# A change to a kernel

A Trainium2 kernel in raw Bass. Each change is traced through the code before it is run; then its result is given, and at the end why.

## The inputs

From the reference program:

~~~python
D_MODEL = 1024
BATCH = 1
SEQ = 1024
DEPTH = 2
CHUNK = 64
N_MIXERS = 2
POOL_WINDOWS = (2, 4, 8, 16)
N_POOL_GROUPS = len(POOL_WINDOWS)
POOL_GROUP = D_MODEL // N_POOL_GROUPS
N_HEADS = 8
HEAD_DIM = D_MODEL // N_HEADS
CONV_WIDTH = 4
D_FF = 4 * D_MODEL
RMS_EPS = 1e-6
PROJ_WIDTH = 4 * D_MODEL + 2 * N_HEADS
N_POOL_LAYERS = (DEPTH + 1) // 2
N_MLSTM_LAYERS = DEPTH // 2
kernel_name = "hybrid_pool_mlstm_sandwich_trunk"
_drawn_inputs = setup_inputs
def setup_inputs(seed: int = 0) -> dict:
    key = jax.random.key(seed)
    ks = jax.random.split(key, 20)
    nrm = jax.random.normal
    f32 = jnp.float32
    x = nrm(ks[0], (BATCH, SEQ, D_MODEL), f32)
    mix_pre_g = 1.0 + 0.02 * nrm(ks[1], (DEPTH, D_MODEL), f32)
    mix_post_g = 1.0 + 0.02 * nrm(ks[2], (DEPTH, D_MODEL), f32)
    ffn_pre_g = 1.0 + 0.02 * nrm(ks[3], (DEPTH, D_MODEL), f32)
    ffn_post_g = 1.0 + 0.02 * nrm(ks[4], (DEPTH, D_MODEL), f32)
    pool_w = nrm(ks[5], (N_POOL_LAYERS, N_POOL_GROUPS, POOL_GROUP, POOL_GROUP), f32) * POOL_GROUP ** -0.5
    pool_b = 0.02 * nrm(ks[6], (N_POOL_LAYERS, D_MODEL), f32)
    pool_scale = 1.0 + 0.1 * nrm(ks[7], (N_POOL_LAYERS, D_MODEL), f32)
    mlstm_w_in = nrm(ks[8], (N_MLSTM_LAYERS, D_MODEL, PROJ_WIDTH), f32) * D_MODEL ** -0.5
    mlstm_conv_w = nrm(ks[9], (N_MLSTM_LAYERS, CONV_WIDTH, 2 * D_MODEL), f32) * CONV_WIDTH ** -0.5
    mlstm_conv_b = 0.02 * nrm(ks[10], (N_MLSTM_LAYERS, 2 * D_MODEL), f32)
    mlstm_i_bias = 0.1 * nrm(ks[11], (N_MLSTM_LAYERS, N_HEADS), f32)
    mlstm_f_bias = (jnp.linspace(3.0, 6.0, N_HEADS, dtype=f32)[None, :]
                    + 0.1 * nrm(ks[12], (N_MLSTM_LAYERS, N_HEADS), f32))
    mlstm_head_norm_w = 1.0 + 0.02 * nrm(ks[13], (N_MLSTM_LAYERS, D_MODEL), f32)
    mlstm_w_out = nrm(ks[14], (N_MLSTM_LAYERS, D_MODEL, D_MODEL), f32) * D_MODEL ** -0.5
    mlp_w1 = nrm(ks[15], (DEPTH, D_MODEL, D_FF), f32) * D_MODEL ** -0.5
    mlp_w2 = nrm(ks[16], (DEPTH, D_FF, D_MODEL), f32) * D_FF ** -0.5
    return {"x": x, "mix_pre_g": mix_pre_g, "mix_post_g": mix_post_g,
            "ffn_pre_g": ffn_pre_g, "ffn_post_g": ffn_post_g,
            "pool_w": pool_w, "pool_b": pool_b, "pool_scale": pool_scale,
            "mlstm_w_in": mlstm_w_in, "mlstm_conv_w": mlstm_conv_w, "mlstm_conv_b": mlstm_conv_b,
            "mlstm_i_bias": mlstm_i_bias, "mlstm_f_bias": mlstm_f_bias,
            "mlstm_head_norm_w": mlstm_head_norm_w, "mlstm_w_out": mlstm_w_out,
            "mlp_w1": mlp_w1, "mlp_w2": mlp_w2}
def setup_inputs(seed=0):
    import zlib
    import numpy as np
    out = dict(_drawn_inputs(seed))
    spreads = {}
    factors = {'mix_post_g': 2.89,
     'ffn_pre_g': 9.132,
     'ffn_post_g': 8.855,
     'mlstm_conv_b': 8.0,
     'mlstm_i_bias': 64.0,
     'mlstm_head_norm_w': 26.815}
    for name, (base, spread) in spreads.items():
        noise = np.random.default_rng([zlib.crc32(name.encode()), seed]).standard_normal(out[name].shape)
        drawn = base * np.exp(spread * noise) if base else spread * noise
        out[name] = __import__('jax').numpy.asarray(drawn.astype(out[name].dtype))
    for name, factor in factors.items():
        out[name] = (out[name] * factor).astype(out[name].dtype)
    return out
~~~

## The kernel

This version passes the check below. Parts that the changes do not touch are left out, as marked.

~~~python
from contextlib import ExitStack
import numpy as np
import concourse.bass as bass
from concourse import mybir
ALU = mybir.AluOpType
ACT = mybir.ActivationFunctionType
F32 = mybir.dt.float32
F32R = mybir.dt.float32r
RADD = bass.bass_isa.ReduceOp.add
P = 128
D = 1024
SEQ = 1024
HALVES = 2
T = SEQ // HALVES
KT = D // P
D_FF = 4 * D
HEADS = 8
HEAD_DIM = D // HEADS
TAPS = 4
LC = 128
CPH = T // LC
WINDOWS = (2, 4, 8, 16)
GROUP = D // len(WINDOWS)
HALO = 16
# ... lines 25 to 27 left out
BLK = 8 * P
FT = 4
W1_BLOCKS = FT
W2_BLOCKS = KT // 2
CHUNK_BLOCKS = W1_BLOCKS + W2_BLOCKS
CHUNKS = D_FF // (FT * P)
POOL_BLOCKS = 2
HEAD_BLOCKS = 4
GATE_ROW_F = 32
D_POOL = 0
# ... lines 38 to 43 left out
SPLIT = 2
BANKS = 4
STEPS = HALVES * HEADS
V_MIX_PRE, V_MIX_POST, V_FFN_PRE, V_FFN_POST = 0, 16, 32, 48
V_POOL_B, V_POOL_S = 64, 72
# ... lines 49 to 64 stand in the diff
    cuts = sorted({0, CHUNKS - 1, *marks, *last})
    out, at = [], 0
    for c in cuts:
        out.append((at, c + 1, marks.get(c)))
        at = c + 1
# ... lines 70 to 72 left out
def plan():
    p = {"block": {}, "dram": [], "group": {}, "evac": [], "block_end": []}
    evacs = {"dve": 0, "act": 0}
    def block(key, dram):
        p["block"][key] = len(p["dram"])
        p["dram"].append(dram)
    def group(key, engine):
        p["group"][key] = len(p["evac"])
        evacs[engine] += 1
# ... lines 82 to 93 stand in the diff
                block(("w1", layer, half, c, f), D_MLP[layer] + c * CHUNK_BLOCKS + f)
                group(("w1", layer, half, c, f), "act")
                block_ends()
            for b in range(W2_BLOCKS):
                block(("w2", layer, half, c, b), D_MLP[layer] + c * CHUNK_BLOCKS + W1_BLOCKS + b)
# ... lines 99 to 113 stand in the diff
        if heads_out(j) is not None:
            project_out(heads_out(j))
# ... lines 116 to 125 left out
    mlp(1, 1)
    return p
# ... lines 128 to 144 stand in the diff
    NB = len(DRAM)
    with ExitStack() as ctx:
        def sb(name, shape, dt=F32):
            return ctx.enter_context(nc.sbuf_tensor(name, shape, dt))
        def psum(name, shape):
            return ctx.enter_context(nc.psum_tensor(name, shape, F32))
        def sem(name):
            return ctx.enter_context(nc.semaphore(name))
        hn_hi = [sb(f"hn_hi{h}", [P, KT, T], F32R) for h in range(HALVES)]
        hn_lo = [sb(f"hn_lo{h}", [P, KT, T], F32R) for h in range(HALVES)]
# ... lines 155 to 160 left out
        vecs = sb("vecs", [P, VECS])
        consts = sb("consts", [P, CONSTS])
        ident = consts[:, C_IDENT:C_IDENT + P]
        mask = consts[:, C_MASK:C_MASK + T]
        eps = sb("eps", [P, 1])
        sq = sb("sq", [P, T])
        acc = sb("acc", [P, T])
# ... lines 168 to 170 left out
        step_t = sb("step_t", [P, T])
        relu_sq = sb("relu_sq", [P, T])
        ones = sb("ones", [P, P])
        pool_bs = sb("pool_bs", [P, KT])
        craw = sb("craw", [P, 2, HALO + T])
        taps = sb("taps", [P, 2 * HEADS, HALO])
        win = sb("win", [P, 2, HALO + T])
        qT = sb("qT", [P, 2, T])
        kT = sb("kT", [P, T])
        vT = sb("vT", [P, T])
        oT = sb("oT", [P, 2, T])
        mx_b = sb("mx_b", [P, 2, T])
        inter_b = sb("inter_b", [P, 2, T])
        qs = sb("qs", [P, T])
        kw = sb("kw", [P, T])
        v_tok = sb("v_tok", [P, CPH, HEAD_DIM + 1])
        prob = sb("prob", [P, T])
        hnorm = sb("hnorm", [P, T])
# ... lines 189 to 191 left out
        cols = sb("cols", [P, 2, CPH, P])
        small = sb("small", [P, 8, CPH])
# ... lines 194 to 207 stand in the diff
        hn0_part = sem("hn0_part_ready")
        hn0_hi = sem("hn0_high_ready")
        hn0_tiles = sem("hn0_tiles_ready")
        hidhi_ready = sem("hidden_high_ready")
        consts_set = sem("consts_set")
# ... lines 213 to 215 left out
        group_done = sem("group_done")
        evac_s = {"dve": sem("evac_dve"), "act": sem("evac_act")}
# ... lines 218 to 225 stand in the diff
        rstd_ready = sem("rstd_ready")
        xold_landed = {w: [sem(f"xold_landed_{w}{i}") for i in range(2)] for w in ("act", "pool")}
# ... lines 228 to 263 left out
        block = ctx.enter_context(nc.Block())
        CHAINS = [
# ... lines 266 to 275 left out
        LAST_GROUP = {
            ("pool", 0): ("pool", 0, 7), ("pool", 1): ("pool", 1, 7),
            ("mlp0", 0): ("w2", 0, 0, CHUNKS - 1, 7), ("mlp0", 1): ("w2", 0, 1, CHUNKS - 1, 7),
# ... lines 279 to 288 stand in the diff
            eng.wait_ge(evac_s[who], count + add)
        def hid_tile(layer, half, c):
# ... lines 291 to 295 left out
        def _(sp):
# ... lines 297 to 301 left out
            def loads(first, end):
                for n in range(first, end):
                    load(n, weights[DRAM[n]])
            def mlp(layer, half):
                for a, b, what in segments(layer, half):
                    n0 = BLOCK["w1", layer, half, a, 0]
                    if b - a > 1:
                        with sp.Fori(0, b - a) as i:
                            for k in range(CHUNK_BLOCKS):
                                at = i * CHUNK_BLOCKS + (DRAM[n0] + k)
                                load(n0 + k, weights[bass.ds(at, 1), :, :].rearrange("o p f -> (o p) f"),
# ... lines 313 to 320 stand in the diff
            loads(BLOCK["gate", 0], BLOCK["w1", 1, 0, 0, 0])
            mlp(1, 0)
            mlp(1, 1)
        @block.tensor
        def _(pe):
            def split_ready(n, add=0):
                pe.wait_ge(hi_ready, n + 1 + add)
                pe.wait_ge(lo_ready, n + 1 + add)
            def bank_free(g, i=0):
# ... lines 330 to 340 stand in the diff
                for k, t in enumerate(tiles):
                    if before:
                        before(k)
                    c = cols_of(k)
                    a, b = w_hi[:, slot, c:c + P], w_lo[:, slot, c:c + P]
                    nc.tensor.matmul(o, a, hi[:, t, :], start=(k == 0), stop=False)
# ... lines 347 to 363 stand in the diff
                    for d in range(2):
                        if ks[0] == 0:
                            bank_free(g0 + d, i)
# ... lines 367 to 375 left out
                        if k == FT - 1:
                            last.then_inc(group_done, 1)
# ... lines 378 to 383 left out
            def mlp(layer, half):
                first_of_all = (layer, half) == (0, 0)
                if not first_of_all:
                    pe.wait_ge(hn_ready, CHAIN["pool" if layer == 0 else "lstm", half] + 1)
                for a, b, what in segments(layer, half):
                    def chunk(i):
# ... lines 390 to 398 left out
                        second_product(n0 + W1_BLOCKS, g0 + W1_BLOCKS, hid_tile(layer, half, a), i)
                    if b - a > 1:
                        with pe.Fori(0, b - a) as i:
# ... lines 402 to 409 stand in the diff
                three_passes(GROUPS[key], n % SPLIT, lambda k: k * P, hn_hi[half], hn_lo[half], range(KT))
            def turn_gates(half):
# ... lines 412 to 414 left out
                for c in range(CPH):
                    last = nc.tensor.transpose(core[3][:, c * P:(c + 1) * P], rows[:, c * LC:(c + 1) * LC], ident)
                last.then_inc(gate_cols, 1)
# ... lines 418 to 455 left out
            def turn_back(j):
# ... lines 457 to 461 left out
                last.then_inc(hT_done, 1)
            def lstm():
                pe.wait_ge(vecs_in_s, 32)
                for j in range(STEPS + 1):
# ... lines 466 to 469 left out
                    if j < STEPS and j % HEADS == 0:
                        pe.wait_ge(hn_ready, CHAIN["mlp0", half] + 1)
                        project(("gate", half), BLOCK["gate", half], half)
                    for t, work in enumerate((turn, updates, numerators, turn_back)):
# ... lines 474 to 476 left out
                            turn_gates(half)
                        if j:
# ... lines 479 to 495 stand in the diff
                for o in outs:
                    ins = eng.scalar_tensor_tensor(out=o, in0=src, scalar=g, in1=rstd[:, :],
                                                   op0=ALU.mult, op1=ALU.mult)
                return ins
            steps.finish(eng.tensor_tensor(step_t[:, :], src, rstd[:, :], ALU.mult))
            for o in reversed(outs):
                ins = eng.tensor_scalar(o, step_t[:, :], g, 1.0, ALU.mult, ALU.mult)
            return ins
        def sum_of_squares(eng, steps, src, n):
            for k in range(KT):
                if k == 0:
                    steps.finish(eng.tensor_tensor(acc[:, :], src[:, k, :], src[:, k, :], ALU.mult))
                    continue
                steps.finish(eng.tensor_tensor(sq[:, :], src[:, k, :], src[:, k, :], ALU.mult))
                ins = eng.tensor_tensor(acc[:, :], acc[:, :], sq[:, :], ALU.add)
                if k < KT - 1:
                    steps.finish(ins)
            ins.then_inc(acc_ready, 1)
# ... lines 514 to 517 left out
        def xold_load(eng, chain, k):
            (_, half), _, _, source = CHAINS[chain]
            at = KT * chain + k
            if at >= 2:
                eng.wait_ge(xold_used, at - 1)
            src = x_in[half, k] if source == "input" else x_scratch[half, k]
            eng.dma_start(xold[:, at % 2, :], src).then_inc(xold_landed[by(chain)[0]][at % 2], 16)
        def xnew_store(eng, chain, k):
            (_, half), _, pre, _ = CHAINS[chain]
            eng.wait_ge(xnew_ready, KT * chain + k + 1)
            if pre is None:
# ... lines 529 to 535 stand in the diff
                xold_load(eng, chain, 0)
            for k in range(KT):
# ... lines 538 to 544 stand in the diff
                eng.wait_ge(xnew_ready, at + 1)
                eng.sem_inc(xold_used, 1)
                if dma:
                    xnew_store(eng, chain, k)
        def norm_parts(eng, steps, half, gain, n):
            eng.wait_ge(rstd_ready, n + 1)
# ... lines 551 to 559 left out
        def chain_end(eng, steps, chain):
            (_, half), _, pre, _ = CHAINS[chain]
            norm_parts(eng, steps, half, pre, NORM_PRE[chain])
# ... lines 563 to 580 stand in the diff
                key, _, pre, _ = CHAINS[chain]
                half = key[1]
# ... lines 583 to 586 left out
                if pre is not None:
                    total(NORM_PRE[chain])
                    chain_end(pool, steps, chain)
# ... lines 590 to 602 stand in the diff
        @block.scalar
        def _(act):
            steps = OwnSteps(act, act_own)
            def split_hi(n, add=0, landed=0):
                if n >= NB:
                    return
                act.wait_ge(raw_landed[n % RAW], 16 * (n // RAW + 1) + landed)
                if n >= SPLIT:
                    act.wait_ge(group_done, BLOCK_END[n - SPLIT] + add)
                nc.scalar.copy(w_hi[:, n % SPLIT, :], raw[:, n % RAW, :]).then_inc(hi_ready, 1)
            def root(n):
                src = tot
                if n in FOREGROUND:
                    act.wait_ge(sq_summed, KT * (FOREGROUND.index(n) + 1))
                    src = core[3]
# ... lines 618 to 624 stand in the diff
                    n0 = BLOCK["w1", layer, half, a, 0]
                    g0 = GROUPS["w1", layer, half, a, 0]
                    t0 = hid_tile(layer, half, a)
                    def chunk(i):
                        for k in range(CHUNK_BLOCKS):
# ... lines 630 to 632 left out
                            act.wait_ge(group_done, g0 + k + 1 + i * 12)
# ... lines 634 to 636 left out
                            nc.scalar.activation(r, bank[(g0 + k) % BANKS][:, :], ACT.Relu).then_inc(evac_s["act"], 1)
                            act.wait_ge(evac_s["act"], EVAC[g0 + k][1] + i * EVACS["act"])
                            nc.scalar.activation(hid_hi[:, k, :], r, ACT.Square).then_inc(hidhi_ready, 1)
                    if b - a > 1:
                        with act.Fori(0, b - a) as i:
# ... lines 642 to 650 stand in the diff
                t = [y[half][0:HEADS, i, :] for i in range(8)]
                act.wait_ge(gate_z, half + 1)
                steps.finish(nc.scalar.activation(t[2], t[1], ACT.Abs))
                steps.finish(nc.scalar.activation(t[3], t[2], ACT.Exp, scale=-1.0))
                nc.scalar.activation(t[4], t[3], ACT.Ln, bias=1.0).then_inc(gate_l, 1)
            def gate_weights(half):
# ... lines 657 to 662 left out
                nc.scalar.activation(rows[96:96 + HEADS, :], t[7], ACT.Exp, scale=-1.0).then_inc(gate_exp, 1)
# ... lines 664 to 743 left out
            def by_tokens(j):
# ... lines 745 to 752 left out
                last.then_inc(kw_ready, 1)
                nc.scalar.copy(v_tok[:, :, 0:HEAD_DIM],
                               core[1][:, :].rearrange("p (c d) -> p c d", c=CPH)).then_inc(vtok_ready, 1)
            def head_squares(j):
# ... lines 757 to 759 left out
                for c in range(CPH):
                    o = (c % 2) * (HEAD_DIM + 1)
                    last = nc.scalar.activation(hnorm[:, c * LC:(c + 1) * LC],
                                                core[2 + c // 2][:, o:o + HEAD_DIM], ACT.Square,
                                                accum_out=small[:, 0, c:c + 1])
                last.then_inc(ssq_ready, 1)
            def head_root(j):
                act.wait_ge(den_ready, j + 1)
                nc.scalar.activation(small[:, 6, :], small[:, 5, :], ACT.Sqrt, bias=eps[:, :],
                                     scale=1.0 / HEAD_DIM).then_inc(hstd_ready, 1)
# ... lines 770 to 817 stand in the diff
            mlp(1, 0)
            mlp(1, 1)
# ... lines 820 to 826 stand in the diff
            for k in range(KT):
                xnew_store(act, last, k)
                if k + 2 < KT:
                    xold_load(act, last, k + 2)
            act.wait_ge(out_stored["act"], 16 * KT)
# ... lines 832 to 838 stand in the diff
                dve.wait_ge(hi_ready, n + 1 + add_b)
                dve.tensor_tensor(w_lo[:, n % SPLIT, :], raw[:, n % RAW, :],
                                  w_hi[:, n % SPLIT, :].bitcast(F32), ALU.subtract).then_inc(lo_ready, 1)
# ... lines 842 to 893 stand in the diff
                        k = 2 * b + d
                        g = g0 + k
                        dve.wait_ge(group_done, g + 1 + add_g)
                        if first:
                            dve.tensor_copy(y[half][:, k, :], bank[g % BANKS][:, :]).then_inc(evac_s["dve"], 1)
# ... lines 899 to 916 stand in the diff
                            dve.wait_ge(evac_s["act"], EVAC[g0 + f][1] + i * EVACS["act"])
                            r = relu[f % 2][:, :]
                            if t0 + f:
                                dve.wait_ge(hid_ready, t0 + f + i * FT)
                            steps.finish(dve.tensor_tensor(relu_sq[:, :], r, r, ALU.mult))
# ... lines 922 to 929 stand in the diff
                            chunk(i)
# ... lines 931 to 938 stand in the diff
                t = [y[half][0:HEADS, i, :] for i in range(8)]
                g = GROUPS["gate", half]
                dve.wait_ge(group_done, g + 1)
# ... lines 942 to 944 left out
                dve.tensor_scalar(t[1], o[fr:fr + HEADS, :], vecs[fr:fr + HEADS, bi:bi + 1], None,
                                  ALU.add).then_inc(gate_z, 1)
                steps.finish(dve.tensor_scalar(t[0], o[0:HEADS, :], vecs[0:HEADS, bi:bi + 1], None, ALU.add))
                dve.wait_ge(gate_z, half + 1)
                dve.sem_inc(evac_s["dve"], 1)
# ... lines 950 to 1111 left out
            dve.memset(m_run[:, 0:1], 0.0)
            steps.finish(dve.memset(v_tok[:, :, HEAD_DIM:], 1.0))
# ... lines 1114 to 1136 stand in the diff
            dve.wait_ge(stored[who], 16 * KT)
            dve.sem_inc(hn_ready, 1)
# ... lines 1139 to 1143 left out
            last = len(CHAINS) - 1
            reciprocal_root(norms.pop(0))
            add_residual(dve, steps, last, False)
def kernel(x, mix_pre_g, mix_post_g, ffn_pre_g, ffn_post_g, pool_w, pool_b, pool_scale,
# ... lines 1148 to 1155 left out
        first = tiles_of(w1, KT, P)
# ... lines 1157 to 1169 left out
    outs = [tiles_of(w_out[0][g * FT * P:(g + 1) * FT * P], FT, 2 * P) for g in range(2)]
    stream = np.concatenate([pool_blocks, *mlp_blocks(w1[0], w2[0]), gate_block.reshape(1, P, BLK),
                             heads.reshape(-1, P, BLK), *outs, *mlp_blocks(w1[1], w2[1])])
# ... lines 1173 to 1178 left out
    biases[GATE_ROW_F:GATE_ROW_F + HEADS, 0] = np.asarray(mlstm_f_bias)[0]
    vectors = np.ascontiguousarray(np.concatenate([*columns, biases], axis=1))
# ... lines 1181 to 1192 stand in the diff
    build(nc, *args, out)
    result = run_bass_kernel_spmd(nc, [arrays], core_ids=[0]).results[0]["out_tiles"]
    return result.transpose(1, 2, 0, 3).reshape(1, D, SEQ).transpose(0, 2, 1)
~~~

## The check

Each version is built for the chip and then run in the instruction-level simulator with its race detector on. The run must end, and the outputs must be finite and agree with the reference within bounds. A version can fail by a data race, a semaphore race, a deadlock, NaN or inf, wrong values, a read of memory that it has not written, or a refusal by the build. The simulator fills memory that was never written with NaN and refuses most reads of bytes that still belong to an earlier tile.

## Change 1, to the kernel above

~~~diff
--- before.py
+++ after.py
@@ -49,16 +49,19 @@
 V_CONV_W, V_CONV_B = 80, 144
 V_HEAD_NORM, V_GATE_B = 160, 168
 VECS = 169
-C_IDENT, C_MASK, C_INV = 0, P, P + T
-CONSTS = P + T + len(WINDOWS) * HALO
+C_IDENT, C_MASK = 0, P
+CONSTS = P + T
+NW = len(WINDOWS)
+B_SELF, B_NEXT, B_FIRST = 0, NW * P, NW * (P + HALO)
+BANDS = NW * (P + 2 * HALO)
 MLP_INTERLUDES = {
-    (0, 0): {0: "norm", 1: None, 2: "pool", 3: "norm", 5: "norm"},
+    (0, 0): {0: "norm", 2: "norm"},
     (0, 1): {0: "norm", 2: "norm"},
     (1, 0): {0: "norm", 2: "norm"},
     (1, 1): {0: "norm"},
 }
 LSTM_NORM_STEPS = (2, 5, 11, 14)
-WINDOW_CHUNKS = (1, 2)
+SECOND_POOL = ("W3 W4 G0 G1 W5 W6 G2 G3 W7 G4 G5 S0 S1 S2 S3 S4 S5 G6 G7 S6 S7").split()
 def segments(layer, half):
     marks = MLP_INTERLUDES[layer, half]
     last = {CHUNKS - 2} if (layer, half) == (1, 1) else set()
@@ -82,12 +85,14 @@
         p["evac"].append((engine, evacs[engine]))
     def block_ends():
         p["block_end"].append(len(p["evac"]))
-    def pool(half):
+    def pool():
         for b in range(POOL_BLOCKS):
-            block(("pool", half, b), D_POOL + b)
-            for d in range(4):
-                group(("pool", half, 4 * b + d), "dve" if half else "act")
-            block_ends()
+            block(("pool", b), D_POOL + b)
+        for half in range(HALVES):
+            for d in range(KT):
+                group(("pool", half, d), "act")
+        for b in range(POOL_BLOCKS):
+            p["block_end"].append(KT + 4 * (b + 1))
     def mlp(layer, half):
         for c in range(CHUNKS):
             for f in range(W1_BLOCKS):
@@ -99,15 +104,13 @@
                 for d in range(2):
                     group(("w2", layer, half, c, 2 * b + d), "dve")
                 block_ends()
-            if MLP_INTERLUDES[layer, half].get(c) == "pool":
-                pool(1)
     def project_out(g):
         for b in range(W2_BLOCKS):
             block(("out", g, b), D_OUT + (g % 2) * W2_BLOCKS + b)
             for d in range(2):
                 group(("out", g, 2 * b + d), "dve")
             block_ends()
-    pool(0)
+    pool()
     mlp(0, 0)
     mlp(0, 1)
     for j in range(STEPS):
@@ -128,17 +131,21 @@
 class OwnSteps:
     def __init__(self, engine, sem):
         self.engine, self.sem, self.n, self.loop = engine, sem, 0, 0
-    def finish(self, ins):
+    def begin(self, ins):
         self.n += 1
         ins.then_inc(self.sem, 1)
-        self.engine.wait_ge(self.sem, self.n + self.loop)
+        return self.n
+    def end(self, n):
+        self.engine.wait_ge(self.sem, n + self.loop)
+    def finish(self, ins):
+        self.end(self.begin(ins))
     def repeat(self, i, per):
         self.loop = i * per
         self.start, self.per = self.n, per
     def repeated(self, times):
         assert self.n - self.start == self.per, (self.n - self.start, self.per)
         self.n, self.loop = self.start + self.per * times, 0
-def build(nc, x_in, weights, vecs_in, consts_in, out):
+def build(nc, x_in, x_tokens, weights, vecs_in, consts_in, bands_in, out):
     plan_ = plan()
     BLOCK, DRAM, GROUPS, EVAC, BLOCK_END = (
         plan_["block"], plan_["dram"], plan_["group"], plan_["evac"], plan_["block_end"])
@@ -194,14 +201,32 @@
         zrow = sb("zrow", [HEADS, LC])
         m_run = sb("m_run", [HEADS, STEPS])
         relu = [kw, prob]
-        parts = [sq, acc]
-        squares = [qs, vT, kT, oT[:, 0, :]]
+        parts = [inter_b[:, 0, :], inter_b[:, 1, :]]
+        squares = [qs[:, :], vT[:, :], kT[:, :], oT[:, 0, :], oT[:, 1, :], hnorm[:, :],
+                   craw[:, 0, 0:T], craw[:, 1, 0:T]]
+        token_sq = mx_b[:, :, :].rearrange("p a t -> p (a t)")
+        x_halo = qT[:, :, :].rearrange("p a t -> p (a t)")
+        ssq = sb("ssq", [P, 2, HALVES * CPH])
+        rs = sb("rs", [P, HALVES * CPH])
+        band_consts = cols[:, :, :, :].rearrange("p h c r -> p (h c r)")[:, 0:BANDS]
+        self_band = [kw[:, :], prob[:, :], sq[:, :], acc[:, :]]
+        next_band = [win[:, i // CPH, (i % CPH) * NW * HALO:(i % CPH + 1) * NW * HALO] for i in range(HALVES * CPH)]
+        def x_tok(half, c):
+            if half == 1 and c < 0:
+                return x_halo
+            return y[half][:, 2 * c:2 * c + 2, :].rearrange("p a t -> p (a t)")
         bank = [psum(f"bank{i}", [P, T]) for i in range(BANKS)]
         core = [psum(f"core{i}", [P, T]) for i in range(4)]
         x_scratch = nc.dram_tensor("x_scratch", [HALVES, KT, P, T], F32).ap()
         row_scratch = nc.dram_tensor("row_scratch", [HALVES, 2, HEADS, T], F32).ap()
         vecs_in_s = sem("vectors_landed")
-        x_in_s = [sem(f"x_in_landed{i}") for i in range(KT // 2 + 1)]
+        x_tok_s = [sem(f"x_tokens_landed{i}") for i in range(HALVES * CPH)]
+        bands_in_s = sem("band_constants_landed")
+        x_halo_s = sem("x_halo_landed")
+        tok_std = sem("token_roots_ready")
+        bands_ready = sem("bands_ready")
+        windows_done = sem("windows_done")
+        pooled_hi = sem("pooled_high_ready")
         bs_ready = sem("pool_bias_ready")
         sq_ready = sem("square_ready")
         sq_summed = sem("square_summed")
@@ -218,8 +243,6 @@
         hid_ready = sem("hidden_ready")
         hn_ready = sem("hn_ready")
         pooled_ready = sem("pooled_ready")
-        xn_ready = sem("normed_tile_ready")
-        xn_used = sem("normed_tile_used")
         acc_ready = sem("acc_ready")
         tot_ready = sem("total_ready")
         std_ready = sem("std_ready")
@@ -279,10 +302,11 @@
             ("lstm", 0): ("out", 1, 7), ("lstm", 1): ("out", 3, 7),
             ("mlp1", 0): ("w2", 1, 0, CHUNKS - 1, 7), ("mlp1", 1): ("w2", 1, 1, CHUNKS - 1, 7),
         }
-        NORM_FIRST = (0, 3)
-        NORM_POST = (1, 4, 6, 8, 10, 12, 14, 15)
-        NORM_PRE = (2, 5, 7, 9, 11, 13)
-        FOREGROUND = (0, 1, 2, 15)
+        NORM_POST = (0, 2, 4, 6, 8, 10, 12, 13)
+        NORM_PRE = (1, 3, 5, 7, 9, 11)
+        NORMS = 14
+        FOREGROUND = (0, 1, 13)
+        BACKGROUND = 2
         EVACS = {"act": W1_BLOCKS, "dve": KT}
         def evacuated(eng, key, add=0):
             who, count = EVAC[GROUPS[key]]
@@ -313,8 +337,6 @@
                                      i * CHUNK_BLOCKS)
                     else:
                         loads(n0, n0 + CHUNK_BLOCKS)
-                    if what == "pool":
-                        loads(BLOCK["pool", 1, 0], BLOCK["pool", 1, 0] + POOL_BLOCKS)
             loads(0, POOL_BLOCKS)
             mlp(0, 0)
             mlp(0, 1)
@@ -330,11 +352,11 @@
                 if g >= BANKS:
                     who, count = EVAC[g - BANKS]
                     pe.wait_ge(evac_s[who], count + i * EVACS[who])
-            def sum_squares(n):
-                for k in range(KT):
+            def sum_squares(n, tiles=range(KT)):
+                for k in tiles:
                     at = KT * FOREGROUND.index(n) + k
                     pe.wait_ge(sq_ready, at + 1)
-                    nc.tensor.matmul(core[3][:, :], ones[:, :], squares[at % 4][:, :],
+                    nc.tensor.matmul(core[3][:, :], ones[:, :], squares[k],
                                      start=(k == 0), stop=(k == KT - 1)).then_inc(sq_summed, 1)
             def three_passes(g, slot, cols_of, hi, lo, tiles, before=None):
                 n, o = len(tiles), bank[g % BANKS][:, :]
@@ -347,17 +369,32 @@
                     nc.tensor.matmul(o, a, lo[:, t, :], start=False, stop=False)
                     last = nc.tensor.matmul(o, b, hi[:, t, :], start=False, stop=(k == n - 1))
                 last.then_inc(group_done, 1)
-            def pool(half):
-                for b in range(POOL_BLOCKS):
-                    n = BLOCK["pool", half, b]
-                    split_ready(n)
-                    for d in range(4):
-                        g = GROUPS["pool", half, 4 * b + d]
-                        bank_free(g)
-                        w = 2 * b + d // 2
-                        pe.wait_ge(pooled_ready, KT * half + 2 * w + 2)
-                        three_passes(g, n % SPLIT, lambda k: (2 * (d // 2) + k) * GROUP + (d % 2) * P,
-                                     hn_hi[half], hn_lo[half], [2 * w, 2 * w + 1])
+            def window_tile(half, k):
+                w, at = k // 2, KT * half + k
+                o = core[at % 3]
+                if at >= 3:
+                    pe.wait_ge(pooled_ready, at - 2)
+                for c in range(CPH):
+                    i = half * CPH + c
+                    pe.wait_ge(bands_ready, i + 1)
+                    f = slice(k * P, (k + 1) * P)
+                    last = nc.tensor.matmul(o[:, c * LC:(c + 1) * LC], x_tok(half, c)[:, f],
+                                            self_band[c][:, w * P:(w + 1) * P],
+                                            start=True, stop=(i == 0))
+                    if i:
+                        last = nc.tensor.matmul(o[:, c * LC:c * LC + HALO], x_tok(half, c - 1)[:, f],
+                                                next_band[i - 1][:, w * HALO:(w + 1) * HALO],
+                                                start=False, stop=True)
+                last.then_inc(windows_done, 1)
+            def pool_group(half, d):
+                b, w = d // 4, d // 2
+                split_ready(BLOCK["pool", b])
+                g = GROUPS["pool", half, d]
+                bank_free(g)
+                pe.wait_ge(pooled_ready, KT * half + 2 * w + 2)
+                three_passes(g, BLOCK["pool", b] % SPLIT,
+                             lambda k: (2 * (w % 2) + k) * GROUP + (d % 2) * P,
+                             hn_hi[half], hn_lo[half], [2 * w, 2 * w + 1])
             def second_product(n0, g0, tile0, i=0):
                 split_ready(n0, i * CHUNK_BLOCKS)
                 for ks in (range(FT - 1), [FT - 1]):
@@ -402,8 +439,6 @@
                             chunk(i)
                     else:
                         chunk(0)
-                    if what == "pool":
-                        pool(1)
             def project(key, n, half):
                 split_ready(n)
                 bank_free(GROUPS[key])
@@ -479,17 +514,29 @@
                             work(j - 1)
                 g = STEPS // FT - 1
                 second_product(BLOCK["out", g, 0], GROUPS["out", g, 0], hid_tile("lstm", 0, g))
+            for k in range(KT):
+                window_tile(0, k)
+            for d in range(KT):
+                pool_group(0, d)
+            pe.wait_ge(x_halo_s, 16)
+            for k in range(3):
+                window_tile(1, k)
             pe.wait_ge(consts_set, 2)
             sum_squares(0)
-            pool(0)
-            sum_squares(1)
-            sum_squares(2)
+            for step in SECOND_POOL:
+                k = int(step[1])
+                if step[0] == "W":
+                    window_tile(1, k)
+                elif step[0] == "G":
+                    pool_group(1, k)
+                else:
+                    sum_squares(1, [k])
             mlp(0, 0)
             mlp(0, 1)
             lstm()
             mlp(1, 0)
             mlp(1, 1)
-            sum_squares(15)
+            sum_squares(NORMS - 1)
         def normed(eng, steps, outs, src, gain):
             g = vecs[:, gain:gain + 1]
             if eng is not nc.gpsimd:
@@ -529,7 +576,7 @@
                 eng.dma_start(out[half, k], y[half][:, k, :]).then_inc(out_stored[by(chain)[0]], 16)
             else:
                 eng.dma_start(x_scratch[half, k], y[half][:, k, :]).then_inc(stored[by(chain)[0]], 16)
-        def add_residual(eng, steps, chain, dma):
+        def add_residual(eng, steps, chain, dma, beside=None):
             (_, half), post, _, _ = CHAINS[chain]
             eng.wait_ge(rstd_ready, NORM_POST[chain] + 1)
             if dma:
@@ -538,7 +585,10 @@
                 if dma and k + 1 < KT:
                     xold_load(eng, chain, k + 1)
                 at = KT * chain + k
-                steps.finish(normed(eng, steps, [step_t[:, :]], y[half][:, k, :], post + k))
+                scaled = steps.begin(normed(eng, steps, [step_t[:, :]], y[half][:, k, :], post + k))
+                if beside:
+                    beside(k)
+                steps.end(scaled)
                 who, before = by(chain)
                 eng.wait_ge(xold_landed[who][at % 2], 16 * (before * KT // 2 + k // 2 + 1))
                 eng.tensor_tensor(y[half][:, k, :], xold[:, at % 2, :], step_t[:, :], ALU.add).then_inc(xnew_ready, 1)
@@ -563,18 +613,11 @@
             who, before = by(chain)
             eng.wait_ge(stored[who], 16 * KT * (before + 1))
             eng.sem_inc(hn_ready, 1)
-        def first_norm_tile(eng, steps, half, k):
-            at = KT * half + k
-            if at >= 2:
-                eng.wait_ge(xn_used, at - 1)
-            if k:
-                eng.wait_ge(xn_ready, at)
-            normed(eng, steps, [craw[:, at % 2, HALO:]], y[half][:, k, :], V_MIX_PRE + k).then_inc(xn_ready, 1)
         @block.gpsimd
         def _(pool):
             steps = OwnSteps(pool, pool_own)
             def total(n):
-                pool.wait_ge(acc_ready, n + 1 - 3)
+                pool.wait_ge(acc_ready, n - BACKGROUND + 1)
                 pool.wait_ge(rstd_ready, n)
                 nc.gpsimd.partition_all_reduce(tot[:, :], acc[:, :], P, RADD).then_inc(tot_ready, 1)
             def background(chain):
@@ -590,13 +633,6 @@
             pool.memset(eps[:, :], EPS).then_inc(consts_set, 1)
             pool.memset(ones[:, :], 1.0).then_inc(consts_set, 1)
             pool.wait_ge(vecs_in_s, 32)
-            pool.wait_ge(hn_ready, 1)
-            pool.wait_ge(x_in_s[KT // 2], 16)
-            sum_of_squares(pool, steps, y[1], NORM_FIRST[1])
-            total(NORM_FIRST[1])
-            pool.wait_ge(rstd_ready, NORM_FIRST[1] + 1)
-            for k in range(KT):
-                first_norm_tile(pool, steps, 1, k)
             for chain in range(1, len(CHAINS) - 1):
                 background(chain)
             pool.wait_ge(out_stored["pool"], 16 * KT)
@@ -618,7 +654,7 @@
                     if n:
                         act.wait_ge(rstd_ready, n)
                 else:
-                    act.wait_ge(tot_ready, n + 1 - 3)
+                    act.wait_ge(tot_ready, n - BACKGROUND + 1)
                 nc.scalar.activation(tot[:, :], src[:, :], ACT.Sqrt, bias=eps[:, :], scale=1.0 / D).then_inc(std_ready, 1)
             def mlp(layer, half):
                 for a, b, what in segments(layer, half):
@@ -642,9 +678,6 @@
                             chunk(i)
                     else:
                         chunk(0)
-                    if what == "pool":
-                        for k in range(POOL_BLOCKS):
-                            split_hi(BLOCK["pool", 1, k] + 1)
                     if what == "norm":
                         root(norms.pop(0))
             def gates(half):
@@ -770,48 +803,71 @@
             def head_norm(j):
                 head_squares(j)
                 head_root(j)
-            def square(i, src):
-                if i >= 4:
-                    act.wait_ge(sq_summed, i - 3)
-                nc.scalar.activation(squares[i % 4][:, :], src, ACT.Square).then_inc(sq_ready, 1)
-            norms = list(range(16))
+            def square(n, k):
+                i = FOREGROUND.index(n)
+                half = 1 if n == NORMS - 1 else 0
+                if i:
+                    act.wait_ge(sq_summed, KT * (i - 1) + k + 1)
+                nc.scalar.activation(squares[k], y[half][:, k, :], ACT.Square).then_inc(sq_ready, 1)
+            def token_roots(half):
+                for c in range(half * CPH, (half + 1) * CPH):
+                    act.wait_ge(x_tok_s[c], 16)
+                    steps.finish(nc.scalar.activation(token_sq, x_tok(half, c % CPH), ACT.Square,
+                                                      accum_out=ssq[:, 0, c:c + 1]))
+                s = slice(half * CPH, (half + 1) * CPH)
+                act.wait_ge(consts_set, 1)
+                nc.scalar.activation(ssq[:, 1, s], ssq[:, 0, s], ACT.Sqrt, bias=eps[:, :],
+                                     scale=1.0 / D).then_inc(tok_std, 1)
+            def pooled_high(half, k):
+                at = KT * half + k
+                act.wait_ge(windows_done, at + 1)
+                nc.scalar.activation(hn_hi[half][:, k, :], core[at % 3][:, :], ACT.Copy,
+                                     scale=vecs[:, V_MIX_PRE + k:V_MIX_PRE + k + 1]).then_inc(pooled_hi, 1)
+            def pool_out(half, k):
+                g = GROUPS["pool", half, k]
+                act.wait_ge(group_done, g + 1)
+                nc.scalar.activation(y[half][:, k, :], bank[g % BANKS][:, :], ACT.Identity,
+                                     bias=pool_bs[:, k:k + 1],
+                                     scale=vecs[:, V_POOL_S + k:V_POOL_S + k + 1]).then_inc(evac_s["act"], 1)
+            norms = list(range(NORMS))
+            for c in range(CPH):
+                act.dma_start(x_tok(0, c), x_tokens[0, c]).then_inc(x_tok_s[c], 16)
+            act.dma_start(consts[:, :], consts_in).then_inc(vecs_in_s, 16)
             act.dma_start(vecs[:, :], vecs_in).then_inc(vecs_in_s, 16)
-            act.dma_start(consts[:, :], consts_in).then_inc(vecs_in_s, 16)
-            for i in range(KT // 2):
-                act.dma_start(y[0][:, 2 * i:2 * i + 2, :],
-                              x_in[0, 2 * i:2 * i + 2].rearrange("k p t -> p k t")).then_inc(x_in_s[i], 16)
-            act.dma_start(y[1][:, :, :], x_in[1].rearrange("k p t -> p k t")).then_inc(x_in_s[KT // 2], 16)
+            act.dma_start(band_consts, bands_in).then_inc(bands_in_s, 16)
+            for c in range(CPH):
+                act.dma_start(x_tok(1, c), x_tokens[1, c]).then_inc(x_tok_s[CPH + c], 16)
+            act.dma_start(x_halo, x_tokens[0, CPH - 1]).then_inc(x_halo_s, 16)
+            token_roots(0)
+            for b in range(POOL_BLOCKS):
+                split_hi(b)
+            act.wait_ge(vecs_in_s, 32)
             for k in range(KT):
-                if k % 2 == 0:
-                    act.wait_ge(x_in_s[k // 2], 16)
-                square(k, y[0][:, k, :])
-            act.wait_ge(consts_set, 2)
-            root(norms.pop(0))
-            split_hi(0)
+                pooled_high(0, k)
+            token_roots(1)
             act.wait_ge(bs_ready, 1)
-            for b in range(POOL_BLOCKS):
-                split_hi(b + 1)
-                for d in range(4):
-                    k = 4 * b + d
-                    g = GROUPS["pool", 0, k]
-                    act.wait_ge(group_done, g + 1)
-                    nc.scalar.activation(y[0][:, k, :], bank[g % BANKS][:, :], ACT.Identity,
-                                         bias=pool_bs[:, k:k + 1],
-                                         scale=vecs[:, V_POOL_S + k:V_POOL_S + k + 1]).then_inc(evac_s["act"], 1)
-                    act.wait_ge(evac_s["act"], EVAC[g][1])
-                    square(KT + k, y[0][:, k, :])
+            for k in range(KT):
+                pool_out(0, k)
+                act.wait_ge(evac_s["act"], EVAC[GROUPS["pool", 0, k]][1])
+                square(0, k)
             for k in range(2):
                 xold_load(act, 0, k)
             root(norms.pop(0))
+            outs = {4: (0, 1), 6: (2, 3), 7: (4, 5, 6, 7)}
             for k in range(KT):
+                pooled_high(1, k)
                 xnew_store(act, 0, k)
-                square(2 * KT + k, y[0][:, k, :])
+                square(1, k)
                 if k + 2 < KT:
                     xold_load(act, 0, k + 2)
+                for d in outs.get(k, ()):
+                    pool_out(1, d)
+                    if d == 3:
+                        split_hi(POOL_BLOCKS)
             root(norms.pop(0))
             for k in range(KT):
                 act.wait_ge(hn0_part, k + 1)
-                nc.scalar.copy(hn_hi[0][:, k, :], parts[k % 2][:, :]).then_inc(hn0_hi, 1)
+                nc.scalar.copy(hn_hi[0][:, k, :], parts[k % 2]).then_inc(hn0_hi, 1)
             mlp(0, 0)
             mlp(0, 1)
             lstm()
@@ -820,7 +876,7 @@
             last = len(CHAINS) - 1
             for k in range(KT):
                 evacuated(act, ("w2", 1, 1, CHUNKS - 1, k))
-                square(3 * KT + k, y[1][:, k, :])
+                square(NORMS - 1, k)
             for k in range(2):
                 xold_load(act, last, k)
             root(norms.pop(0))
@@ -832,7 +888,7 @@
         @block.vector
         def _(dve):
             steps = OwnSteps(dve, dve_own)
-            norms = list(range(16))
+            norms = list(range(NORMS))
             def split_lo(n, add_b=0, add_g=0):
                 if n >= NB:
                     return
@@ -842,52 +898,33 @@
             def reciprocal_root(n):
                 dve.wait_ge(std_ready, n + 1)
                 dve.reciprocal(rstd[:, :], tot[:, :]).then_inc(rstd_ready, 1)
-            def windows(half, tiles):
-                pooled = hnorm
-                for k in tiles:
-                    at = KT * half + k
-                    src = craw[:, at % 2, :]
-                    if half == 0:
-                        first_norm_tile(dve, steps, 0, k)
-                    dve.wait_ge(xn_ready, at + 1)
-                    if half == 0:
-                        steps.finish(dve.memset(src[:, 0:HALO], 0.0))
-                    else:
-                        steps.finish(dve.tensor_copy(src[:, 0:HALO], taps[:, k, :]))
-                    if half == 0:
-                        steps.finish(dve.tensor_copy(taps[:, k, :], src[:, T:T + HALO]))
-                    g = k // 2
-                    cur, w, lost = src, 1, 0
-                    while w < WINDOWS[g]:
-                        lost += w
-                        nxt = win[:, (w.bit_length() + 1) % 2, :]
-                        steps.finish(dve.tensor_tensor(nxt[:, lost:], cur[:, lost:], cur[:, lost - w:HALO + T - w],
-                                                       ALU.add))
-                        cur, w = nxt, 2 * w
-                    steps.finish(dve.scalar_tensor_tensor(out=pooled[:, :], in0=cur[:, HALO:], scalar=1.0 / w,
-                                                          in1=src[:, HALO:], op0=ALU.mult, op1=ALU.subtract))
-                    if half == 0:
-                        inv = consts[:, C_INV + g * HALO:C_INV + (g + 1) * HALO]
-                        steps.finish(dve.tensor_tensor(cur[:, HALO:2 * HALO], cur[:, HALO:2 * HALO], inv, ALU.mult))
-                        steps.finish(dve.tensor_tensor(pooled[:, 0:HALO], cur[:, HALO:2 * HALO],
-                                                       src[:, HALO:2 * HALO], ALU.subtract))
-                    steps.finish(dve.tensor_copy(hn_hi[half][:, k, :], pooled[:, :]))
-                    steps.finish(dve.tensor_tensor(hn_lo[half][:, k, :], pooled[:, :],
-                                                   hn_hi[half][:, k, :].bitcast(F32), ALU.subtract))
-                    dve.sem_inc(xn_used, 1)
-                    dve.sem_inc(pooled_ready, 1)
-            def pool_out(half):
-                for b in range(POOL_BLOCKS):
-                    split_lo(BLOCK["pool", half, b] + 1)
-                    for d in range(4):
-                        k = 4 * b + d
-                        g = GROUPS["pool", half, k]
-                        dve.wait_ge(group_done, g + 1)
-                        dve.tensor_scalar(y[half][:, k, :], bank[g % BANKS][:, :],
-                                          vecs[:, V_POOL_B + k:V_POOL_B + k + 1],
-                                          vecs[:, V_POOL_S + k:V_POOL_S + k + 1],
-                                          ALU.add, ALU.mult).then_inc(evac_s["dve"], 1)
-            def take_out(half, n0, g0, first, add_b=0, add_g=0, beside=None):
+            def token_bands(half):
+                dve.wait_ge(tok_std, half + 1)
+                dve.wait_ge(bands_in_s, 16)
+                s = slice(half * CPH, (half + 1) * CPH)
+                steps.finish(dve.reciprocal(rs[:, s], ssq[:, 1, s]))
+                if half:
+                    dve.wait_ge(windows_done, KT)
+                for c in range(CPH):
+                    i = half * CPH + c
+                    r = rs[:, i:i + 1]
+                    dve.tensor_scalar(next_band[i], band_consts[:, B_NEXT:B_FIRST], r, None, ALU.mult)
+                    ins = dve.tensor_scalar(self_band[c], band_consts[:, B_SELF:B_NEXT], r, None, ALU.mult)
+                    if i == 0:
+                        steps.finish(ins)
+                        ins = dve.tensor_scalar(
+                            self_band[c].rearrange("p (w n) -> p w n", w=NW)[:, :, 0:HALO],
+                            band_consts[:, B_FIRST:BANDS].rearrange("p (w n) -> p w n", w=NW),
+                            r, None, ALU.mult)
+                    ins.then_inc(bands_ready, 1)
+            def pooled_low(half, k):
+                at = KT * half + k
+                dve.wait_ge(pooled_hi, at + 1)
+                dve.scalar_tensor_tensor(out=hn_lo[half][:, k, :], in0=core[at % 3][:, :],
+                                         scalar=vecs[:, V_MIX_PRE + k:V_MIX_PRE + k + 1],
+                                         in1=hn_hi[half][:, k, :].bitcast(F32),
+                                         op0=ALU.mult, op1=ALU.subtract).then_inc(pooled_ready, 1)
+            def take_out(half, n0, g0, first, add_b=0, add_g=0):
                 for b in range(W2_BLOCKS):
                     split_lo(n0 + b + 1, add_b)
                     for d in range(2):
@@ -899,18 +936,12 @@
                         else:
                             dve.tensor_tensor(y[half][:, k, :], bank[g % BANKS][:, :], y[half][:, k, :],
                                               ALU.add).then_inc(evac_s["dve"], 1)
-                    if beside:
-                        beside(W1_BLOCKS + b)
             def mlp(layer, half):
                 for a, b, what in segments(layer, half):
                     n0 = BLOCK["w1", layer, half, a, 0]
                     g0 = GROUPS["w1", layer, half, a, 0]
                     t0 = hid_tile(layer, half, a)
                     m0 = (2 * layer + half) * CHUNKS * FT + a * FT
-                    def beside(k):
-                        if (layer, half) == (0, 0) and a in WINDOW_CHUNKS and k % 2:
-                            tile = WINDOW_CHUNKS.index(a) * CHUNK_BLOCKS // 2 + k // 2
-                            windows(1, [tile])
                     def chunk(i):
                         for f in range(W1_BLOCKS):
                             split_lo(n0 + f + 1, i * CHUNK_BLOCKS)
@@ -922,8 +953,7 @@
                             dve.wait_ge(hidhi_ready, m0 + f + 1 + i * FT)
                             dve.tensor_tensor(hid_lo[:, f, :], relu_sq[:, :], hid_hi[:, f, :].bitcast(F32),
                                               ALU.subtract).then_inc(hid_ready, 1)
-                            beside(f)
-                        take_out(half, n0 + W1_BLOCKS, g0 + W1_BLOCKS, a == 0, i * CHUNK_BLOCKS, i * 12, beside)
+                        take_out(half, n0 + W1_BLOCKS, g0 + W1_BLOCKS, a == 0, i * CHUNK_BLOCKS, i * 12)
                     if b - a > 1:
                         with dve.Fori(0, b - a) as i:
                             steps.repeat(i, W1_BLOCKS)
@@ -931,8 +961,6 @@
                         steps.repeated(b - a)
                     else:
                         chunk(0)
-                    if what == "pool":
-                        pool_out(1)
                     if what == "norm":
                         reciprocal_root(norms.pop(0))
             def gates(half):
@@ -1114,23 +1142,24 @@
             dve.wait_ge(vecs_in_s, 32)
             dve.tensor_tensor(pool_bs[:, :], vecs[:, V_POOL_B:V_POOL_B + KT], vecs[:, V_POOL_S:V_POOL_S + KT],
                               ALU.mult).then_inc(bs_ready, 1)
+            token_bands(0)
+            for b in range(POOL_BLOCKS):
+                split_lo(b)
+            for k in range(KT):
+                pooled_low(0, k)
+            token_bands(1)
             reciprocal_root(norms.pop(0))
-            dve.wait_ge(rstd_ready, 1)
-            split_lo(0)
-            windows(0, range(KT))
-            for b in range(POOL_BLOCKS):
-                split_lo(b + 1)
+            add_residual(dve, steps, 0, False, lambda k: pooled_low(1, k))
+            split_lo(POOL_BLOCKS)
             reciprocal_root(norms.pop(0))
-            add_residual(dve, steps, 0, False)
-            reciprocal_root(norms.pop(0))
-            dve.wait_ge(rstd_ready, 3)
+            dve.wait_ge(rstd_ready, 2)
             for k in range(KT + 1):
                 if k < KT:
-                    normed(dve, steps, [parts[k % 2][:, :]], y[0][:, k, :], V_FFN_PRE + k).then_inc(hn0_part, 1)
+                    normed(dve, steps, [parts[k % 2]], y[0][:, k, :], V_FFN_PRE + k).then_inc(hn0_part, 1)
                 if k:
                     dve.wait_ge(hn0_hi, k)
                     dve.wait_ge(hn0_part, k)
-                    dve.tensor_tensor(hn_lo[0][:, k - 1, :], parts[(k - 1) % 2][:, :],
+                    dve.tensor_tensor(hn_lo[0][:, k - 1, :], parts[(k - 1) % 2],
                                       hn_hi[0][:, k - 1, :].bitcast(F32), ALU.subtract).then_inc(hn0_tiles, 1)
                     dve.wait_ge(hn0_tiles, k)
             who, before = by(0)
@@ -1181,12 +1210,18 @@
     assert vectors.shape == (P, VECS)
     at = np.arange(P)
     causal = np.where(at[:, None] <= at[None, :], 0.0, NEG).astype(np.float32)
-    first = np.concatenate([1.0 / np.minimum(np.arange(HALO) + 1, w) for w in WINDOWS]).astype(np.float32)
-    constants = np.concatenate([np.eye(P, dtype=np.float32), *[causal] * CPH,
-                                np.broadcast_to(first, (P, first.size))], axis=1)
+    def band(w, to, first=False):
+        lag = to[None, :] - at[:, None]
+        mean = np.where((lag >= 0) & (lag < w), 1.0, 0.0) / (np.minimum(to + 1, w) if first else w)
+        return mean - (lag == 0)
+    bands = np.concatenate([*[band(w, at) for w in WINDOWS], *[band(w, P + at[:HALO]) for w in WINDOWS],
+                            *[band(w, at[:HALO], True) for w in WINDOWS]], axis=1).astype(np.float32)
+    constants = np.concatenate([np.eye(P, dtype=np.float32), *[causal] * CPH], axis=1)
+    assert constants.shape == (P, CONSTS) and bands.shape == (P, BANDS)
     x_tiles = np.ascontiguousarray(x[0].T.reshape(KT, P, HALVES, T).transpose(2, 0, 1, 3))
-    arrays = {"x_tiles": x_tiles, "weights": np.ascontiguousarray(stream), "vectors": vectors,
-              "constants": np.ascontiguousarray(constants)}
+    x_tokens = np.ascontiguousarray(x[0].reshape(HALVES, CPH, P, D))
+    arrays = {"x_tiles": x_tiles, "x_tokens": x_tokens, "weights": np.ascontiguousarray(stream), "vectors": vectors,
+              "constants": np.ascontiguousarray(constants), "bands": bands}
     nc = bacc.Bacc("TRN2", target_bir_lowering=False, num_devices=1)
     args = [nc.dram_tensor(name, a.shape, F32, kind="ExternalInput").ap() for name, a in arrays.items()]
     out = nc.dram_tensor("out_tiles", x_tiles.shape, F32, kind="ExternalOutput").ap()
~~~

### Trace

1. The diff, hunk by hunk.
- Constants: `BANDS` = 4*(128+32) = 640; `SECOND_POOL` is added; the pool interlude leaves chunk 2.
- `plan`: one `pool()` with two weight blocks and groups 0..15, all evacuated by "act"; block ends are 12 and 16.
- `OwnSteps`: `begin`/`end` split out of `finish`.
- Buffers: `squares` has eight tiles, `parts` moves to `inter_b`; `x_tok`, `x_halo` (qT), `token_sq` (mx_b), band views on cols, kw, prob, sq, acc and win are added, with small `ssq` and `rs`.
- Semaphores: `x_tok_s`, `bands_in_s`, `x_halo_s`, `tok_std`, `bands_ready`, `windows_done`, `pooled_hi` are added; `xn_ready` and `xn_used` go.
- Norms renumbered to 14.
- SP loads: the second pool load goes.
- PE: `window_tile` into core[0..2], `pool_group`, interleaved second half.
- `add_residual` gains `beside`; GpSimd loses its first norm.
- ACT: token roots, `pooled_high`, `pool_out`, the `outs` schedule.
- DVE: `token_bands`, `pooled_low`.
- Host: band matrices, token layout.

2. View sizes. kw, prob, sq and acc hold 512 floats, equal to NW*P. `next_band` ends at column 256 of 528 in win. `band_consts` takes 640 of the 1024 floats of cols. mx_b and qT hold 1024 each, the token row. All fit; growth is only `ssq` and `rs`, 16+8 floats per partition.

3. Band mathematics. The lag is to minus at, and the mean has the identity subtracted, which matches pooled minus source. The next band covers P+0..15, at most 15 tokens back, which suits windows up to 16. For i=0 the first HALO columns are overwritten by the `B_FIRST` form after `steps.finish(ins)`. The reciprocal root scales band rows by token, and the gain is applied by feature in `pooled_high`. Sound.

4. PSUM accumulation in `window_tile`. Each c issues `start=True` on 128 columns, then adds HALO columns at once. A later start clears bits over the bank but not data, and no earlier c adds again. The one-tile i=0 case stops alone. Closed by the order inside the c loop.

5. Bank reuse among core[0..2]. W at index `at` waits `pooled_ready >= at-2`, the increment of `pooled_low` at-3, which itself followed `pooled_hi`. ACT reads core[at%3] first, DVE second after `pooled_hi`. No two engines meet on one bank.

6. Band rewriting. `token_bands(1)` waits `windows_done >= 8`, so self bands are no longer read. `next_band[3]` is in win half 0 and the new ones start in win half 1, so i=4 still finds index 3. `bands_ready` rises on the later DVE instruction of each pair; that queue is strict FIFO.

7. Could the first half's tokens be overwritten early? `pool_out(0,0)` writes y[0] tile 0 after `group_done >= 1`. On PE all eight `window_tile(0,k)` precede `pool_group(0,0)`, and matmuls complete in program order. The half-1 halo reads `x_halo` rather than y[0]. The ordering holds for half 0.

8. The same question for half 1, where the order is interleaved. `x_tok(1,c)` is y[1] tiles 2c and 2c+1 flattened: tile 2c holds features 0..511, tile 2c+1 holds 512..1023. `window_tile(1,k)` reads features k*128..k*128+127 of every c, so k=4..7 read the odd tiles 1, 3, 5, 7. `pool_out(1,d)` writes whole tile d.
- d=0 writes tile 0, last read by W3, which precedes G0: safe.
- d=1 writes tile 1, still needed by W5, W6, W7 at c=0 (and at c=1 through `x_tok(half, c - 1)`).

9. Does any wait hold `pool_out(1,1)` until W7? PE order is "W3 W4 G0 G1 W5 W6 G2 G3 W7". ACT at k=4 runs `pooled_high(1,4)` (W4), `xnew_store(act,0,4)`, `square(1,4)`, possibly an xold load, then `pool_out` for 0 and 1. Its wait is `act.wait_ge(group_done, g + 1)` with g=9, so 10: G1 only. The next ACT wait concerning W5 is `pooled_high(1,5)`, which comes after the write. The stores wait on DVE: `xnew_ready >= 5`, which follows `pooled_low(1,4)` and not W5.

10. Could PE instead be held behind, making a fixed order the other way? W5 (at=13) waits `pooled_ready >= 11`, W6 12, W7 13. The last comes from `pooled_low(1,4)`, which depends on `pooled_hi` 13 and not on `pool_out`. G2's bank check needs evacuation of group 6, a half-0 one. Hence PE reads of y[1][:,1,128:512] and the ACT write of y[1][:,1,:] are unordered either way. W7 becomes ready about when residual tile 4 finishes, near the ACT write, with W6, G2 and G3 ahead of it, so W7 may well read pooled output as tokens.

11. A second instance: `outs` at k=6 writes tiles 2 and 3 after G2 and G3. Tile 3 holds features 512..1023 of c=1, read by W7, which PE issues after G3. `pooled_high(1,7)` comes later on ACT. Unordered too. At k=7 the writes 4..7 follow `pooled_high(1,7)`, so W7 is done.

12. Deadlock check. ACT `root(0)` needs eight S sums; PE reaches them after W0..W2 of half 1, which need `token_bands(1)`, and that precedes DVE's `reciprocal_root`. W3 needs `pooled_low(1,0)`, issued inside the residual's first trip. G4 needs `pooled_ready` 14 and evacuation of group 8, both reachable. G6 needs 16, after S5, whose square is made at ACT k=5. `split_hi(2)` after d=3 waits `group_done >= 12`, which is G3. No cycle appears.

13. Weighing. Sizes, bands, PSUM accumulation and waits hold. The unordered pair in y[1] tile 1, between `pool_out(1,1)` and W5..W7, exists on every schedule; corrupted values would follow only on some. The forecast is a data race on y[1], with tile 3 a second case.

Verdict before the run: it fails with a data race (chance of passing: 4 in 100).

### Result

The version failed with a data race.

~~~text
RaceCondition: Single-core race (core 0)
WRITE(y1) without proper synchronization with prior op READ(y1) which is PE instruction #168, but this WRITE is only synchronized with PE instructions through #164.
Prior Instruction I-1351 :  PE Matmult out=[dt.float32@core1_set+128:[[512, 128], [1, 16]]] in=[dt.float32@win_set+560:[[1056, 128], [1, 16]], dt.float32@y1_set+640:[[4096, 128], [1, 128]]] start_tensor_calc=False stop_tensor_calc=True tile_size=(128, 128) tile_position=(0, 0) 
Current Instruction I-8901 : ACT Activation wait:S[group_done]>=10 out=[dt.float32@y1_set+512:[[4096, 128], [1, 512]]] in=[dt.float32@bank1_set:[[512, 128], [1, 512]], dt.float32@pool_bs_set+1:[[8, 128], [1, 1]], dt.float32@vecs_set+73:[[169, 128], [1, 1]], 0] func=ActivationFunctionType.Identity  update:S[evac_act]++1
~~~

## Trying a fix

Steps 8, 9 and 11 found it: I-8901 is `pool_out(1, 1)`, waiting only for `group_done` 10, which covers PE through #164, while I-1351 (#168) reads y1 from 640, in tile 1. Writes 1 to 3 need `windows_done` 16; moving them behind `pooled_high(1, 7)` supplies it for both tiles.

~~~diff
--- before.py
+++ after.py
@@ -854,5 +854,5 @@
                 xold_load(act, 0, k)
             root(norms.pop(0))
-            outs = {4: (0, 1), 6: (2, 3), 7: (4, 5, 6, 7)}
+            outs = {4: (0,), 7: (1, 2, 3, 4, 5, 6, 7)}
             for k in range(KT):
                 pooled_high(1, k)
~~~

At k=7 ACT has waited for `windows_done` 16, so every token read precedes writes 1 to 7; tile 0 was last read by W3, before G0. Evacuation order stays 0 to 7. W7 needs no half-1 evacuation: G2 and G3 reuse the banks of groups 6 and 7. G4 to G7 need groups 8 to 11, evacuated first, and `split_hi(2)` still follows G3. No cycle appears; a fault hidden by the early stop remains the main risk. Chance of passing: 82 in 100.

The patched version passed the check.

The passing run confirms both the order and that this schedule ends; no chip run was made. The patch cures the fault for tiles 1 and 3. The cause's "Writes 1 to 3 need `windows_done` 16" is false for 2: tile 2 holds features 0..511 and was last read by W3, before G0. It moves too because evacuation counts follow group order, so write 2 may no longer run beside W7, although its tile would allow it.

## Why change 1 failed

The rule, from the code and the message: of PE's own work, a group's increment orders only what PE issued before it. Before the change, tile k was a feature tile whose read led through `xn_ready`, `pooled_ready` and the group to its own write; token rows broke that match. The fault can show on a chip too: the Trainium skill's big-picture page calls unsynchronised concurrent access to the same memory a real hazard, and late windows would take pooled output for tokens.

The trace in hindsight. The forecast of a data race on tile 1 was right, and steps 8 and 9 decided it. Step 10's "about when residual tile 4 finishes" was a timing guess; the race does not need it. The second case, tile 3 in step 11, holds by the code but is not named by the message; the patched version moves that write as well, so no run tested it alone. The failing run did not test step 12's deadlock check; the patched version ends with the same PE order but later writes on ACT.

To carry over. When a buffer is overwritten in place while another engine still reads it, list which reads touch each tile in the reader's layout. Then check that the write is ordered after the last of them, by its own wait, an earlier wait on its engine or a chain of waits. On an engine whose instructions complete in order, as PE's matmuls do, the increment of that read or of any later compute instruction (not of a bare nop or `sem_inc`) serves.
